# A change to a kernel

A Trainium2 kernel in raw Bass. Each change is traced through the code before it is run; then its result is given, and at the end why.

## The inputs

From the reference program:

~~~python
D_MODEL = 2048
BATCH = 1
SEQ = 512
DEPTH = 1
DEC_BATCH = 8
DEC_SEQ = 4
PAST_LEN = 2048
PAGE_SIZE = 128
MIX_WIDTH = D_MODEL
GLA_HEADS = 4
GLA_DV = (MIX_WIDTH // 2) // GLA_HEADS
GLA_DK = GLA_DV // 2
GLA_GATE_RANK = 16
GLA_TAU = 16.0
GLA_CHUNK = 64
GLA_QK_W = GLA_HEADS * GLA_DK
GLA_V_W = GLA_HEADS * GLA_DV
SWA_HEADS = 8
SWA_HD = (MIX_WIDTH // 2) // SWA_HEADS
SWA_W = SWA_HEADS * SWA_HD
SWA_PATTERNS = ((128, 1), (512, 4), (2048, 16))
SWA_MAX_WINDOW = 2048
D_FF = 5632
CONV_W = 3
EPS = 1e-6
IN_SIZES = (GLA_QK_W, GLA_QK_W, GLA_V_W, GLA_V_W, GLA_GATE_RANK, SWA_W, SWA_W, SWA_W)
IN_COLS = sum(IN_SIZES)
kernel_name = "hybrid_gla_dilated_swa_convffn_step"
F32 = jnp.float32
_drawn_inputs = setup_inputs
def setup_inputs(seed: int = 0) -> dict:
    key = jax.random.key(seed)
    ks = jax.random.split(key, 20)
    w_past = min(SWA_MAX_WINDOW, PAST_LEN)
    nrm = lambda k, shape: jax.random.normal(k, shape, F32)
    return {
        "x_prompt": nrm(ks[0], (BATCH, SEQ, D_MODEL)),
        "x_sample": nrm(ks[1], (DEC_BATCH, DEC_SEQ, D_MODEL)),
        "state_gla": nrm(ks[2], (DEPTH, DEC_BATCH, GLA_HEADS, GLA_DK, GLA_DV)),
        "cache_swa_k": nrm(ks[3], (DEPTH, DEC_BATCH, w_past, SWA_HEADS, SWA_HD)),
        "cache_swa_v": nrm(ks[4], (DEPTH, DEC_BATCH, w_past, SWA_HEADS, SWA_HD)),
        "state_ffn_conv": nrm(ks[5], (DEPTH, DEC_BATCH, CONV_W - 1, 2 * D_FF)),
        "g_attn_norm": 1.0 + 0.02 * nrm(ks[6], (DEPTH, D_MODEL)),
        "w_in": nrm(ks[7], (DEPTH, D_MODEL, IN_COLS)) * D_MODEL ** -0.5,
        "w_gate_up": nrm(ks[8], (DEPTH, GLA_GATE_RANK, GLA_QK_W)) * GLA_GATE_RANK ** -0.5,
        "b_gate": 0.1 * nrm(ks[9], (DEPTH, GLA_QK_W)),
        "g_gla_norm": 1.0 + 0.02 * nrm(ks[10], (DEPTH, GLA_V_W)),
        "w_out": nrm(ks[11], (DEPTH, MIX_WIDTH, D_MODEL)) * MIX_WIDTH ** -0.5,
        "g_ffn_norm": 1.0 + 0.02 * nrm(ks[12], (DEPTH, D_MODEL)),
        "w_up": nrm(ks[13], (DEPTH, D_MODEL, 2 * D_FF)) * D_MODEL ** -0.5,
        "w_conv": nrm(ks[14], (DEPTH, CONV_W, 2 * D_FF)) * CONV_W ** -0.5,
        "b_conv": 0.02 * nrm(ks[15], (DEPTH, 2 * D_FF)),
        "w_down": nrm(ks[16], (DEPTH, D_FF, D_MODEL)) * D_FF ** -0.5,
        "g_final": 1.0 + 0.02 * nrm(ks[17], (D_MODEL,)),
    }
def setup_inputs(seed=0):
    import zlib
    import numpy as np
    out = dict(_drawn_inputs(seed))
    spreads = {}
    factors = {'g_gla_norm': 6.993, 'g_ffn_norm': 2.938, 'b_conv': 4.219, 'g_final': 2.822}
    for name, (base, spread) in spreads.items():
        noise = np.random.default_rng([zlib.crc32(name.encode()), seed]).standard_normal(out[name].shape)
        drawn = base * np.exp(spread * noise) if base else spread * noise
        out[name] = __import__('jax').numpy.asarray(drawn.astype(out[name].dtype))
    for name, factor in factors.items():
        out[name] = (out[name] * factor).astype(out[name].dtype)
    return out
~~~

## The kernel

This version passes the check below. Parts that the changes do not touch are left out, as marked.

~~~python
import concourse.bass as bass
import numpy as np
from concourse import mybir
F32 = mybir.dt.float32
F32R = mybir.dt.float32r
ACT = mybir.ActivationFunctionType
ALU = mybir.AluOpType
P = 128
D = 2048
KT = D // P
SEQ, NB, NQ = 512, 8, 4
SAMP = NB * NQ
# ... lines 13 to 53 left out
def at(c, it=None, k=0):
# ... lines 55 to 63 left out
def build(nc, A, O):
# ... lines 65 to 255 left out
    product_done, snapped, evicted = sem("product_done"), sem("snapped"), sem("evicted")
    hist_done, scaled_u = sem("hist_done"), sem("scaled_u")
    ci_in, co_ready, co_stored, conv_in = [sem("ci_in0"), sem("ci_in1")], sem("co_ready"), sem("co_stored"), sem("conv_in")
    aff_done, conv_done, silu2_done, prod_done, act_stored = sem("aff_done"), sem("conv_done"), sem("silu2_done"), sem("prod_done"), sem("act_stored")
# ... lines 260 to 269 left out
    act_own, dve_own, pool_own = sem("act_own"), sem("dve_own"), sem("pool_own")
# ... lines 271 to 324 left out
        def load_unit(src, dst, c, it=None, k=0):
# ... lines 326 to 381 left out
        for it in range(2):
# ... lines 383 to 387 left out
        for it in range(GH - 1):
# ... lines 389 to 401 left out
        def load_pair(q, qc, it=None):
# ... lines 403 to 413 left out
        def load_x(m, mc, it=None):
# ... lines 415 to 427 left out
        for it in range(3):
# ... lines 429 to 438 left out
        def load_history(g, gc, it=None):
# ... lines 440 to 448 left out
        for it in range((PAIRS - GT) // LOOPED):
# ... lines 450 to 531 left out
        def steps(x, c, lo, hi, it=None, k=0):
# ... lines 533 to 543 left out
        def project(x, c, it=None, k=0):
# ... lines 545 to 679 left out
        for it in range(HEADS // 2):
# ... lines 681 to 778 left out
        for it in range(GH - 1):
# ... lines 780 to 803 left out
        def product(i, qc, it=None, ks=range(HK)):
# ... lines 805 to 820 left out
        def pair(qc, it=None):
# ... lines 822 to 839 left out
        for it in range((PAIRS - GT) // LOOPED):
# ... lines 841 to 903 left out
    def _(act):
        own = Order(act, act_own)
        def hi(c, it=None, k=0, ffn=None):
# ... lines 907 to 961 left out
        for it in range(HEADS // 2):
# ... lines 963 to 1037 left out
        for it in range(GH - 1):
# ... lines 1039 to 1042 left out
        def out_step(c, it=None, k=0, nxt=True):
# ... lines 1044 to 1046 left out
            if m == 14:
                weight_hi(0, 0)
# ... lines 1049 to 1054 left out
                act.wait_ge(ml_done, KT)
            if it is not None or m < KT - 2:
                act.activation(SQ[:, :], XR[m % 2][:, :], ACT.Square).then_inc(hsq_done, 1)
            g = GF[:, m:m + 1] if it is None else GF[:, bass.ds(it * k + m, 1)]
            act.activation(hb(m if it is None else it * k + m), XR[m % 2][:, :], ACT.Copy, scale=g).then_inc(scaled, 1)
        hi(U_OUT + 2)
        out_step(U_OUT)
        out_step(U_OUT + 1, nxt=False)
        for it in range(6):
            for i in range(2):
                out_step(U_OUT + 2 + i, it, 2)
        def weight_hi(i, qc, it=None):
            n = FORMS * qc + i
            if i == 0:
                act.wait_ge(pair_in[qc % 2], at(32 * (qc // 2 + 1), it, 16 * LOOPED))
            if NEEDS[i]:
                act.wait_ge(added, at(4 * qc + NEEDS[i], it, 4 * LOOPED))
            if n >= 4:
                act.wait_ge(product_done, at(n - 3, it, FORMS * LOOPED))
            elif n:
                act.wait_ge(half_done, 2 * (U_OUT + 15 + n // 2))
            act.activation(up_weight((WH0, WH), n, qc, it), weight_block(qc % 2, *BLOCK_OF[i]), ACT.Copy).then_inc(wf_hi, 1)
        def snap(i, qc, it=None):
            src, dst, n, old = [(ALPHA, S1, 1, 3), (GAMMA, S5, 2, 2), (ALPHA, S2, 3, 1), (ALPHA, S7, 5, 2)][i]
            act.wait_ge(product_done, at(FORMS * qc + n, it, FORMS * LOOPED))
            if qc:
                act.wait_ge(evicted, at(4 * (qc - 1) + old, it, 4 * LOOPED))
            act.activation(dst[:, :], src[qc % 2][:, 0:HALF], ACT.Copy).then_inc(snapped, 1)
        def affine(s, q, qc, it=None):
            act.wait_ge(scaled_u, at(3 * qc + (2 if s else 3), it, 3 * LOOPED))
            act.wait_ge(hist_done, at(qc + 1, it, LOOPED))
            if s == 0:
                act.wait_ge(evicted, at(4 * qc + 4, it, 4 * LOOPED))
            if it is not None or qc:
                act.wait_ge(prod_done, at(2 * qc, it, 2 * LOOPED))
            U, C = (UA, CA) if s == 0 else (UV, CV)
            tile = q + s * FT
            w2 = WC[:, 2, tile:tile + 1] if it is None else WC[:, 2, bass.ds(tile, 1)]
            b = BC[:, tile:tile + 1] if it is None else BC[:, bass.ds(tile, 1)]
            act.activation(C[:, :], U[:, 2:UW], ACT.Identity, scale=w2, bias=b).then_inc(aff_done, 1)
        def gate(qc, it=None):
            act.wait_ge(conv_done, at(2 * qc + 2, it, 2 * LOOPED))
            act.activation(CA[:, :], CA[:, :], ACT.Silu).then_inc(silu2_done, 1)
        out_step(U_OUT + 14)
        def form_high(i, part):
            if part == 0 or (i, part) in ((0, 1), (4, 1)):
                act.wait_ge(tiles_free, [1, 2, 3, 3, 1, 2, 3][i])
                if i == 3:
                    act.wait_ge(half_done, 2 * (U_OUT + KT))
            k = slice(4 * part, 4 * part + 4)
            act.activation(HI[i][:, k, :], HX[i][:, k, :], ACT.Copy).then_inc(form_hi, 1)
        act.wait_ge(scaled, HK)
        form_high(0, 0)
        weight_hi(1, 0)
        form_high(0, 1)
        act.wait_ge(diff_done, EARLY)
        form_high(4, 0)
        form_high(4, 1)
        for i in (1, 5, 2, 6):
            form_high(i, 0)
        act.wait_ge(half_read, 2 * (U_OUT + KT))
        act.activation(hb(KT - 1), XR[1][:, :], ACT.Copy, scale=GF[:, KT - 1:KT]).then_inc(scaled, 1)
        form_high(3, 0)
        weight_hi(2, 0)
        act.wait_ge(diff_done, 4 * HK)
        form_high(1, 1)
        form_high(2, 1)
        weight_hi(3, 0)
        form_high(3, 1)
        snap(0, 0)
        act.wait_ge(acc_done, KT - 1)
        act.wait_ge(h_stored[0], 16 * HK)
        act.activation(XR[0][:, :], XR[0][:, :], ACT.Square).then_inc(hsq_done, 1)
        act.activation(SQ[:, :], XR[1][:, :], ACT.Square).then_inc(hsq_done, 1)
        snap(1, 0)
        weight_hi(4, 0)
        form_high(5, 1)
        weight_hi(5, 0)
        form_high(6, 1)
        snap(2, 0)
# ... lines 1135 to 1146 stand in the diff
            weight_hi(2, qc, it)
            weight_hi(3, qc, it)
            if not first:
                affine(1, *back)
            snap(0, qc, it)
            weight_hi(4, qc, it)
            if not first:
                affine(0, *back)
            snap(1, qc, it)
            weight_hi(5, qc, it)
# ... lines 1157 to 1164 stand in the diff
        for it in range((PAIRS - GT) // LOOPED):
            for j in range(LOOPED):
                segment(it * LOOPED + (GT + j), GT + j, it)
        def down_hi(c):
            act.wait_ge(down_in[c % 2], 16 * (c // 2 + 1))
            if c >= 2:
                act.wait_ge(fhalf_done, 8 * (c - 1))
            else:
                act.wait_ge(product_done, UP_USED - 2 + 2 * c)
            act.activation(WH[c % 2][:, :], UP0[:, c % 2, :], ACT.Copy).then_inc(down_hi_done, 1)
        def quad_hi(i, d):
            n, b = FORMS * d + i, (d + 1) % 2
            if i == 0:
                act.wait_ge(pair_in[b], 16 * PAIRS + 32 * (d // 2 + 1))
            if NEEDS[i]:
                act.wait_ge(part_added, 4 * d + NEEDS[i])
            if n >= 4:
                act.wait_ge(dproduct_done, 2 * (n - 3))
            else:
                act.wait_ge(fhalf_done, 24 + 8 * (n // 2))
            act.activation(ring(WH, n), weight_block(b, *BLOCK_OF[i]), ACT.Copy).then_inc(dw_hi, 1)
        def quad_snap(j, d):
            i, sign = [(0, 1.0), (1, -1.0), (2, -1.0), (4, -1.0)][j]
            if d:
                act.wait_ge(parts_in[j], 16 * d)
            else:
                act.wait_ge(fhalf_done, 2 * KT)
                act.wait_ge(conv_done, 2 * PAIRS)
                act.wait_ge(co_ready, 2 * PAIRS)
            for x in range(2):
                act.wait_ge(dproduct_done, 2 * (FORMS * d + i) + x + 1)
                act.activation(PARTS[j][:, x, :], DBANKS[i](d)[x][:, 0:HALF], ACT.Copy, scale=sign).then_inc(dsnapped, 1)
        def form_hi_(g, i):
            if g > 1:
                act.wait_ge(ddiff_done, 4 * g)
                act.wait_ge(dproduct_done, 2 * (FORMS * (QUADS * (g - 1) - 1) + i + 1))
            else:
                act.wait_ge(forms_in[1], 64)
                act.wait_ge(product_done, UP_USED)
                if i in (1, 2, 3, 4):
                    act.wait_ge(ddiff_done, [0, 2, 3, 4, 1][i])
            act.activation(DHI[i][:, :, :], DF[g % 2][i][:, :, :], ACT.Copy).then_inc(dform_hi, 1)
        last = PAIRS - 1
        act.wait_ge(forms_in[0], 16)
        act.wait_ge(product_done, UP_USED - FORMS + 2)
        act.activation(ACTH[:, :, :], ACTF[:, :, :], ACT.Copy).then_inc(dform_hi, 1)
        snap(3, last)
        down_hi(0)
        affine(1, last, last)
        down_hi(1)
        affine(0, last, last)
        gate(last)
        for i in FIRST_ORDER[0:3]:
            form_hi_(1, i)
        down_hi(2)
        for i in FIRST_ORDER[3:]:
            form_hi_(1, i)
        down_hi(3)
        def down_segment(d):
            g, j = d // QUADS + 1, d % QUADS
            ahead = g + 1 if j == QUADS - 1 and g < GROUPS - 1 else 0
            now = g if j == 0 and g > 1 else 0
            quad_hi(0, d)
            if now:
                form_hi_(now, 3)
            if d:
                quad_snap(3, d - 1)
            quad_hi(1, d)
            if now:
                form_hi_(now, 4)
            quad_hi(2, d)
            if now:
                form_hi_(now, 5)
            quad_hi(3, d)
            if now:
                form_hi_(now, 6)
            quad_snap(0, d)
            quad_hi(4, d)
            if ahead:
                form_hi_(ahead, 0)
# ... lines 1245 to 1301 left out
    def _(dve):
        own = Order(dve, dve_own)
        def lo(c, it=None, k=0):
# ... lines 1305 to 1313 left out
        def read_half(dst, x, scale, c, it=None, k=0, banks=PJ):
# ... lines 1315 to 1416 left out
        for it in range(HEADS // 2):
# ... lines 1418 to 1538 left out
        for it in range(GH - 1):
# ... lines 1540 to 1542 left out
        def out_step(c, it=None, k=0, nxt=True):
# ... lines 1544 to 1572 left out
        def weight_lo(i, qc, it=None):
            n = FORMS * qc + i
            dve.wait_ge(wf_hi, at(n + 1, it, FORMS * LOOPED))
            dve.tensor_tensor(up_weight((WL0, WL), n, qc, it), weight_block(qc % 2, *BLOCK_OF[i]), up_weight((WH0, WH), n, qc, it).bitcast(F32), ALU.subtract).then_inc(wf_lo, 1)
        def add(i, qc, it=None):
            k, s, k2, s2, lows, adds = [(0, 0, 0, 1, 1, 0), (0, 1, 1, 1, 0, 1), (0, 0, 1, 1, 2, 0), (0, 0, 1, 0, 3, 0)][i]
            b = qc % 2
            if i == 0:
                dve.wait_ge(pair_in[b], at(32 * (qc // 2 + 1), it, 16 * LOOPED))
            if lows:
                dve.wait_ge(wf_lo, at(FORMS * qc + lows, it, FORMS * LOOPED))
            if adds:
                dve.wait_ge(added, at(4 * qc + adds, it, 4 * LOOPED))
            dst = weight_block(b, k, s)
            dve.tensor_tensor(dst, dst, weight_block(b, k2, s2), ALU.add).then_inc(added, 1)
        def sample_rows(U):
            return U[:, 2 + SEQ:UW].rearrange("p (b x) -> p b x", x=6)[:, :, 2:6]
        def evict(i, qc, it=None):
            def snapped_(n):
                dve.wait_ge(snapped, at(4 * qc + n, it, 4 * LOOPED))
            def product_(n):
                dve.wait_ge(product_done, at(FORMS * qc + n, it, FORMS * LOOPED))
            a, b, c = ALPHA[qc % 2], BETA[qc % 2], GAMMA[qc % 2]
            early, rest = slice(2, 2 + HALF), slice(2 + HALF, 2 + SEQ)
            cut = SEQ - HALF
            if i == 0:
                snapped_(3)
                product_(4)
                ins = dve.scalar_tensor_tensor(UV[:, early], c[:, 0:HALF], -1.0, S2[:, :], ALU.mult, ALU.subtract)
            elif i == 1:
                snapped_(4)
                if it is not None or qc:
                    dve.wait_ge(co_ready, at(2 * qc, it, 2 * LOOPED))
                dve.scalar_tensor_tensor(UV[:, rest], S7[:, 0:cut], -1.0, S5[:, 0:cut], ALU.mult, ALU.subtract)
                ins = dve.scalar_tensor_tensor(sample_rows(UV), samples(S7[:, cut:HALF]), -1.0, samples(S5[:, cut:HALF]), ALU.mult, ALU.subtract)
            elif i == 2:
                product_(6)
                ins = dve.tensor_tensor(UA[:, early], b[:, 0:HALF], S1[:, :], ALU.add)
            else:
                product_(7)
                dve.tensor_tensor(UA[:, rest], a[:, 0:cut], RN[:, HALF:SEQ], ALU.mult)
                ins = dve.tensor_tensor(sample_rows(UA), samples(a[:, cut:HALF]), samples(RN[:, SEQ:T]), ALU.mult)
            ins.then_inc(evicted, 1)
        def taps(s, q, qc, it=None):
            U, C = (UA, CA) if s == 0 else (UV, CV)
            n = 2 * qc + 2 - s
            dve.wait_ge(aff_done, at(n, it, 2 * LOOPED))
            tile = q + s * FT
            w = [WC[:, i, tile:tile + 1] if it is None else WC[:, i, bass.ds(tile, 1)] for i in range(2)]
            own.mark(dve.scalar_tensor_tensor(C[:, :], U[:, 1:UW - 1], w[1], C[:, :], ALU.mult, ALU.add))
            own.wait()
            dve.scalar_tensor_tensor(C[:, :], U[:, 0:UW - 2], w[0], C[:, :], ALU.mult, ALU.add).then_inc(conv_done, 1)
        def multiply(qc, it=None):
            dve.wait_ge(silu2_done, at(qc + 1, it, LOOPED))
            if it is not None or qc:
                dve.wait_ge(act_stored, at(16 * qc, it, 16 * LOOPED))
            dve.tensor_tensor(PR[:, 0:SEQ], CA[:, 0:SEQ], CV[:, 0:SEQ], ALU.mult).then_inc(prod_done, 1)
            ca, cv = (C_[:, SEQ:CW].rearrange("p (b x) -> p b x", x=6)[:, :, 2:6] for C_ in (CA, CV))
            dve.tensor_tensor(samples(PR[:, SEQ:T]), ca, cv, ALU.mult).then_inc(prod_done, 1)
        def form_low(i, part):
            dve.wait_ge(form_hi, HIGHS.index((i, part)) + 1)
            k = slice(4 * part, 4 * part + 4)
            dve.tensor_tensor(LO[i][:, k, :], HX[i][:, k, :], HI[i][:, k, :].bitcast(F32), ALU.subtract).then_inc(form_lo, 1)
        out_step(U_OUT)
        out_step(U_OUT + 1)
        for it in range(3):
            for i in range(2):
                out_step(U_OUT + 2 + i, it, 2)
        dve.wait_ge(state_stored, 16 * GH)
        dve.wait_ge(sstate_stored, 16 * GH)
        for m in range(HK, 14):
            out_step(U_OUT + m)
            if m > HK:
                differences(m - 1 - HK)
        weight_lo(0, 0)
        differences(5)
        for j in (6, 7):
            first_difference(j)
        add(0, 0)
        out_step(U_OUT + 14)
        add(1, 0)
        form_low(0, 0)
        rest_differences(6, EARLY)
        weight_lo(1, 0)
        add(2, 0)
        form_low(1, 0)
        form_low(4, 0)
        out_step(U_OUT + 15, nxt=False)
        form_low(4, 1)
        rest_differences(7, EARLY + 3)
        form_low(0, 1)
        form_low(1, 1)
        form_low(2, 0)
        weight_lo(2, 0)
        add(3, 0)
        form_low(2, 1)
        form_low(3, 0)
        weight_lo(3, 0)
        form_low(3, 1)
        weight_lo(4, 0)
        form_low(5, 0)
        form_low(5, 1)
        weight_lo(5, 0)
        form_low(6, 0)
        form_low(6, 1)
        weight_lo(6, 0)
        dve.wait_ge(h_stored[0], 16 * HK)
        dve.wait_ge(h_stored[1], 16 * HK)
        dve.wait_ge(sums_done, 4)
        for U in (UA, UV):
            own.mark(dve.memset(U[:, 0:2], 0.0))
        for x in range(2):
            dve.tensor_scalar(RN[:, x * HALF:(x + 1) * HALF], PJ[x][:, 0:HALF], 1.0 / D, EPS, ALU.mult, ALU.add).then_inc(ms_done, 1)
        def first_segment(back):
            evict(0, 0)
            add(1, 1)
            weight_lo(1, 1)
            add(2, 1)
            evict(1, 0)
            weight_lo(2, 1)
            weight_lo(3, 1)
            evict(2, 0)
            add(3, 1)
            weight_lo(4, 1)
            dve.wait_ge(sqrt_done, 2)
            dve.reciprocal(RN[:, :], RN[:, :]).then_inc(rn_done, 1)
            dve.wait_ge(rn_done, 2)
# ... lines 1700 to 1709 stand in the diff
                first_segment(back)
                return
            if it is not None or qc >= 2:
                multiply(qc - 2, it)
            evict(0, qc - 1, it)
            add(1, qc, it)
            weight_lo(1, qc, it)
            evict(1, qc - 1, it)
            add(2, qc, it)
            weight_lo(2, qc, it)
            evict(2, qc - 1, it)
            weight_lo(3, qc, it)
            evict(3, qc - 1, it)
            add(3, qc, it)
            weight_lo(4, qc, it)
            taps(1, *back)
            weight_lo(5, qc, it)
            taps(0, *back)
            weight_lo(6, qc, it)
        for q in range(1, GT):
            segment(q, q)
        for it in range((PAIRS - GT) // LOOPED):
            for j in range(LOOPED):
                segment(it * LOOPED + (GT + j), GT + j, it)
        def down_lo_(c):
            dve.wait_ge(down_hi_done, c + 1)
            dve.tensor_tensor(WL[c % 2][:, :], UP0[:, c % 2, :], WH[c % 2][:, :].bitcast(F32), ALU.subtract).then_inc(down_lo, 1)
        def down_post(c):
            for j in range(4):
                for x in range(2):
                    n = 2 * (4 * c + j) + x
                    if j == 0 and x == 0:
                        dve.wait_ge(h_in[c], 16)
                    dve.wait_ge(fhalf_done, n + 1)
                    o_ = hb(4 * c + j, x * HALF, HALF)
                    dve.tensor_tensor(o_, o_, DBANK[n % 8][:, 0:HALF], ALU.add).then_inc(fhalf_read, 1)
        def quad_lo(i, d):
            n = FORMS * d + i
            dve.wait_ge(dw_hi, n + 1)
            dve.tensor_tensor(ring(WL, n), weight_block((d + 1) % 2, *BLOCK_OF[i]), ring(WH, n).bitcast(F32), ALU.subtract).then_inc(dw_lo, 1)
        def quad_add(i, d):
            k, s, k2, s2, lows, adds = [(0, 0, 0, 1, 1, 0), (0, 1, 1, 1, 0, 1), (0, 0, 1, 1, 2, 0), (0, 0, 1, 0, 3, 0)][i]
            b = (d + 1) % 2
            if i == 0:
                dve.wait_ge(pair_in[b], 16 * PAIRS + 32 * (d // 2 + 1))
            if lows:
                dve.wait_ge(dw_lo, FORMS * d + lows)
            if adds:
                dve.wait_ge(part_added, 4 * d + adds)
            block_ = weight_block(b, k, s)
            dve.tensor_tensor(block_, block_, weight_block(b, k2, s2), ALU.add).then_inc(part_added, 1)
        def quad_evict(j, d, halves=(0, 1)):
            i, s, t = [(3, 1, 0), (5, 0, 0), (6, 0, 1)][j]
            if j < 2:
                dve.wait_ge(parts_in[2 - 2 * j], 16 * (d + 1))
            for x in halves:
                dve.wait_ge(dproduct_done, 2 * (FORMS * d + i) + x + 1)
                got, o_ = DBANKS[i](d)[x][:, 0:HALF], hb(4 * (d % QUADS) + 2 * s + x, t * HALF, HALF)
                if j == 0:
                    ins = dve.scalar_tensor_tensor(o_, got, -1.0, o_, ALU.mult, ALU.add)
                else:
                    ins = dve.tensor_tensor(o_, o_, got, ALU.add)
                ins.then_inc(devicted, 1)
        def form_difference(g, j):
            f, n = DF[g % 2], 4 * (g - 1)
            if j == 0:
                dve.wait_ge(forms_in[g % 2], 64 * ((g + 1) // 2) + (0 if g % 2 else 16))
                dve.tensor_tensor(f[4][:, :, :], f[0][:, :, :], f[1][:, :, :], ALU.subtract).then_inc(ddiff_done, 1)
            elif j == 1:
                dve.wait_ge(ddiff_done, n + 1)
                dve.tensor_tensor(f[1][:, :, :], f[6][:, :, :], f[1][:, :, :], ALU.subtract).then_inc(ddiff_done, 1)
            elif j == 2:
                dve.wait_ge(ddiff_done, n + 2)
                dve.scalar_tensor_tensor(f[2][:, :, :], f[1][:, :, :], -1.0, f[0][:, :, :], ALU.mult, ALU.subtract).then_inc(ddiff_done, 1)
            else:
                dve.wait_ge(ddiff_done, n + 3)
                dve.scalar_tensor_tensor(f[3][:, :, :], f[2][:, :, :], -1.0, f[5][:, :, :], ALU.mult, ALU.subtract).then_inc(ddiff_done, 1)
        def form_lo_(g, i):
            n = forms_before(QUADS * (g - 1), i)
            if i in (0, 5, 6):
# ... lines 1790 to 1793 left out
        multiply(last - 1)
        evict(0, last)
# ... lines 1796 to 1798 left out
        evict(1, last)
        evict(2, last)
        evict(3, last)
        taps(1, last, last)
        down_lo_(1)
        taps(0, last, last)
        multiply(last)
# ... lines 1806 to 1891 left out
    def _(pool):
# ... lines 1893 to 1932 left out
        for it in range(HEADS // 2):
# ... lines 1934 to 1966 left out
        for it in range(GH - 1):
            gla_head(it, 0)
        gla_head(None, GH - 1)
        def add_squares(c, it=None, k=0, first=False):
# ... lines 1971 to 1987 left out
        def store_h(m, mc, it=None):
# ... lines 1989 to 1997 left out
        for it in range(HK - 2):
# ... lines 1999 to 2006 left out
        def pair_rows(q, qc, it=None):
# ... lines 2008 to 2017 left out
            if it is not None or qc:
                pool.wait_ge(conv_done, at(2 * qc, it, 2 * LOOPED))
# ... lines 2020 to 2061 left out
        for it in range((PAIRS - GT) // LOOPED):
# ... lines 2063 to 2175 left out
~~~

## The check

Each version is built for the chip and then run in the instruction-level simulator with its race detector on. The run must end, and the outputs must be finite and agree with the reference within bounds. A version can fail by a data race, a semaphore race, a deadlock, NaN or inf, wrong values, a read of memory that it has not written, or a refusal by the build. The simulator fills memory that was never written with NaN and refuses most reads of bytes that still belong to an earlier tile.

## Change 1, to the kernel above

~~~diff
--- before.py
+++ after.py
@@ -1135,12 +1135,15 @@
         weight_hi(6, 0)
         def segment(q, qc, it=None):
             back = (q - 1, qc - 1, it)
-            weight_hi(0, qc, it)
-            snap(3, qc - 1, it)
+            second = it is None and qc == 2
+            if not second:
+                weight_hi(0, qc, it)
+                snap(3, qc - 1, it)
             if it is None and qc == 1:
                 act.wait_ge(ms_done, 4)
                 act.activation(RN[:, :], RN[:, :], ACT.Sqrt).then_inc(sqrt_done, 1)
-            weight_hi(1, qc, it)
+            if not second:
+                weight_hi(1, qc, it)
             if it is None and qc == 1:
                 act.wait_ge(conv_in, 32)
             first = it is None and qc == 1
@@ -1157,8 +1160,11 @@
             snap(2, qc, it)
             weight_hi(6, qc, it)
             if first:
+                weight_hi(0, 2)
+                snap(3, 1)
                 affine(1, *back)
                 affine(0, *back)
+                weight_hi(1, 2)
             gate(qc - 1, it)
         for q in range(1, GT):
             segment(q, q)
@@ -1700,10 +1706,33 @@
             weight_lo(5, 1)
             evict(3, 0)
             weight_lo(6, 1)
+            weight_lo(0, 2)
+            add(0, 2)
+            add(1, 2)
             taps(1, *back)
+            weight_lo(1, 2)
+            dve.wait_ge(conv_done, 1)
+            evict(0, 1)
             taps(0, *back)
+            evict(1, 1)
+            add(2, 2)
+            multiply(0)
+        def second_segment(back):
+            weight_lo(2, 2)
+            evict(2, 1)
+            weight_lo(3, 2)
+            evict(3, 1)
+            add(3, 2)
+            weight_lo(4, 2)
+            taps(1, *back)
+            weight_lo(5, 2)
+            taps(0, *back)
+            weight_lo(6, 2)
         def segment(q, qc, it=None):
             back = (q - 1, qc - 1, it)
+            if it is None and qc == 2:
+                second_segment(back)
+                return
             weight_lo(0, qc, it)
             add(0, qc, it)
             if it is None and qc == 1:
~~~

### Trace

1. The diff, hunk by hunk.
 - ACT `segment`: `second = it is None and qc == 2` skips `weight_hi(0)`, `snap(3, 1)` and `weight_hi(1)` there (WH ring, S7, ALPHA[1], `wf_hi`, `snapped`).
 - ACT end of segment 1: those three calls are placed around `affine(1)`, `affine(0)` of pair 0, before `gate(0)`.
 - DVE `first_segment`: after `weight_lo(6, 1)` it gains `weight_lo(0, 2)`, `add(0, 2)`, `add(1, 2)`, `weight_lo(1, 2)`, a wait `conv_done` 1, `evict(0, 1)`, `evict(1, 1)`, `add(2, 2)`, `multiply(0)`, interleaved with `taps`.
 - DVE `second_segment`: the rest of segment 2's work, with `segment` returning early (WL, UA, UV, CA, CV, `wf_lo`, `added`, `evicted`, `conv_done`).

2. Is each call issued exactly once? ACT for pair 2: `weight_hi` 0, 1 in segment 1, then 2 to 6 in segment 2. `snap(3, 1)` follows `snap(2, 1)` and precedes `snap(0, 2)`. DVE for pair 2: `weight_lo` 0, 1, then 2 to 6; `add` 0, 1, 2, then 3; `evict` of pair 1: 0, 1, then 2, 3; `multiply(0)` once, since segment 2 no longer reaches `multiply(qc - 2, it)`. `taps(1, 1)` and `taps(0, 1)` stay in segment 2. The totals of `wf_hi`, `wf_lo`, `added`, `snapped`, `evicted`, `prod_done` and `conv_done` at the end of segment 2 equal the old ones, so the loops start with the same counts. This needs GT at least 3, because with GT = 2 pair 2 has `it` set. GT's value is left out; the old guard `if it is not None or qc >= 2` would have no use for its first half unless static pairs reach 2, or for a static bound of 1. The text suits a GT above 2, without proving it.

3. Is pair 2's weight order kept? Old DVE order: wl0, add0, evict, add1, wl1, evict, add2, wl2, evict, wl3, evict, add3, wl4. New order with evictions dropped: wl0, add0, add1, wl1, add2, wl2, wl3, add3, wl4. It is identical. `add(0, 2)` waits `wf_lo` 15, raised by n = 14. `add(1, 2)` waits `added` 9. `add(2, 2)` waits `wf_lo` 16, raised by `weight_lo(1, 2)`, issued earlier. `add(3, 2)` waits `wf_lo` 17, from `weight_lo(2, 2)`. No block is altered before its old reader. Closed.

4. Does `weight_hi` overwrite a ring slot still in use? n = 14 waits `product_done` 11, n = 15 waits 12, n = 16 waits 13: the formula n - 3 is carried by the call itself and holds wherever it is issued. `weight_lo` waits `wf_hi` n + 1, so WL inherits the order.

5. `snap(3, 1)`: n = 5, waits `product_done` 12 and `evicted` 2. It copies ALPHA[1] to S7, whose last reader is `evict(1, 0)`, the second increment of `evicted`. The snap is in the old place relative to the other snaps. Product 12 is form 4 of pair 1, needing `wf_lo` 12 from `weight_lo(4, 1)`, issued well before. Its place ahead of the two affines adds no cycle through a printed line.

6. Could `evict(0, 1)` overwrite UV while pair 0 still reads it? It writes UV[:, 2:274] (T = 544, HALF = 272). Readers in the printed lines: `affine(1, 0, 0)` on ACT and both `taps(1, 0, 0)` instructions. The Trainium skill's VectorE page says the drain makes no same-engine ordering of data safe without a semaphore, so queue position is not enough. The added `dve.wait_ge(conv_done, 1)` does it: the first increment is the second instruction of `taps(1)`, itself behind `own.wait()` on the first, and the first waited `aff_done` 1. All three readers are complete. Later increments cannot meet the value 1 earlier, as `taps(0)` is issued afterwards.

7. `evict(1, 1)` writes UV[:, 274:514] and the sample rows. Pair 0's UV readers are closed by step 6; Pool's copy of the tail rows is covered by its own `co_ready` 2. The old order also had `multiply(0)` before it; does `co_ready` 2 depend on `multiply(0)`? Pool's lines are left out. Printed, Pool waits `conv_done` 2*qc only for qc of 1 or more, and `evicted` 4 is reached before, so nothing shown makes the row copies depend on the product. S7, S5, S2 are guarded by `snapped` 8 and 7.

8. `taps(0, 0, 0)` sits between the evictions and touches UA and CA; neither eviction does. It waits `aff_done` 2 from `affine(0)`, which waits `evicted` 4 and `scaled_u` 3 of pair 0. `evicted` has already become 5 possibly, still at least 4, but can 5 be reached in place of 4? Evictions are in DVE order, and `evict(3, 0)` precedes `evict(0, 1)`. Moreover `evict(0, 1)` follows the wait on `weight_lo(1, 2)`, whose `wf_hi` 16 comes after `affine(0)` on ACT. No ambiguity.

9. `evict(2, 1)` writes UA early. Its reader `taps(0, 0)` must be finished: `multiply(0)` earlier on the queue waits `silu2_done` 1, from `gate(0)`, which waited `conv_done` 2. The wait blocks the queue, so UA is free. `evict(3, 1)` likewise, and its tail rows are behind `co_ready` 2.

10. Deadlock walk. ACT: `weight_hi(0, 2)` needs `pair_in[0]` 64 and product 11; `snap(3, 1)` product 12; `affine(1)` `scaled_u` 2; `affine(0)` `evicted` 4; `weight_hi(1, 2)` product 12 and `added` 8 + NEEDS[1]. NEEDS[1] is at most 2, since old `weight_lo(1)` stood before `add(2)`; `add(0, 2)` and `add(1, 2)` come before `taps(1)`. Then `gate(0)` needs `conv_done` 2. DVE: `weight_lo(0, 2)` needs `wf_hi` 15, `taps(1)` `aff_done` 1, `weight_lo(1, 2)` `wf_hi` 16, `taps(0)` `aff_done` 2, `multiply(0)` `silu2_done` 1. Each is issued on ACT without needing a later DVE item. The queue that loads pair 2 is left out; a load of it behind pair 0's stores would stall, but nothing printed says so.

11. Segment 2. ACT: `weight_hi(2, 2)` and `weight_hi(3, 2)`, NEEDS at most 3, met by `add(2, 2)`. `affine(1, 1)` needs `prod_done` 2 (`multiply(0)`), `scaled_u` 5 and `hist_done` 2, with `evicted` 6 already issued. `snap(0, 2)` needs `evicted` 7, `evict(2, 1)` after `weight_lo(2, 2)`. `weight_hi(6, 2)` needs `add(3, 2)`, which depends on `evict(3, 1)`, product 14. `affine(0, 1)` needs `evicted` 8. `taps(1, 1)` waits `aff_done` 3. The order resolves without a cycle. CA and CV are not overwritten before `prod_done` 2.

12. No operand is new: the same functions and tiles are used, no space grows. Weighed: the riskiest new access is `evict(0, 1)` into UV soon after `taps(1, 0, 0)`, closed by `dve.wait_ge(conv_done, 1)`; behind it stands `evict(1, 1)` ahead of `multiply(0)`, covered by `co_ready`. What remains is unseen load and Pool order. The forecast is that the version passes.

Verdict before the run: it passes the check (chance of passing: 82 in 100).

### Result

The version passed the check.

## Why change 1 passed

A near version failed with a data race:

~~~text
RaceCondition: Single-core race (core 0)
WRITE(u_value_134) without proper synchronization with prior op READ(u_value_134) which is DVE instruction #807, but this WRITE is only synchronized with DVE instructions through #806.
[cut]
~~~

From that version to this one:

~~~diff
--- before.py
+++ after.py
@@ -1712,4 +1712,5 @@
             taps(1, *back)
             weight_lo(1, 2)
+            dve.wait_ge(conv_done, 1)
             evict(0, 1)
             taps(0, *back)
~~~

The riskiest new access is `evict(0, 1)`, now directly after `taps(1, *back)` and `weight_lo(1, 2)`. It overwrites `UV[:, early]`, which the second instruction of `taps(1, ...)` reads as `U[:, 0:UW - 2]`. The first tap is followed by `own.mark` and `own.wait()`; the second only does `.then_inc(conv_done, 1)`. None of the waits in `weight_lo` or `evict` names `conv_done`.

`dve.wait_ge(conv_done, 1)` supplies that order. Value 1 can come only from this second tap, because `taps(0, *back)` is issued after the wait. That tap followed the first, which waited for `aff_done` 1, so pair 0's affine and both taps have finished with UV.

The near version differs by that line alone. Its message names a WRITE to `u_value_134` not ordered after a READ by DVE instruction #807, with order known only through #806. Likely #807 is the second tap, #806 the first (covered by `own.wait()`), and the WRITE `evict(0, 1)`. The deciding rule, from the message, is that the checker counts a semaphore wait, not queue position, as order between two DVE instructions. The old code had `taps(0, ...)`, the gate and `multiply` between, with a wait on `silu2_done`.

On a chip. No chip run of this version is shown, and a pass in the simulator leaves that open.

The trace in hindsight. The forecast was right. Step 6 decided it: the added `conv_done` 1 wait covers the second tap, and the near run confirms it is needed. One false statement there: the skill page is said to hold that "the drain makes no same-engine ordering of data safe". The page speaks of a same-engine read-after-write, and says one intervening DVE op also removes the staleness; here the case is a write after a read. Step 2 also misreads the old guard: the loops call `segment` with `qc` of `GT` or more, so `it is not None` adds nothing once `GT` is 2 or more, and it is the second half, `qc >= 2`, that has a use only if static pairs reach 2. The semaphore counts in steps 3 to 11 recount correctly. Steps 2, 5, 7 and 10 leaned on left-out lines (`GT`, `NEEDS`, the pair loads, Pool); the pass settles those doubts for the simulator.

To carry over. When an eviction is moved up behind taps on the same engine, check that a wait reaches the last tap that reads the overwritten buffer, not just the tap covered by the helper's own wait.
